# A change to a kernel

A Trainium2 kernel in raw Bass for eight cores. Each change is traced through the code before it is run; then its result is given, and at the end why.

## The reference

~~~python
import jax, jax.numpy as jnp
from jax import lax
import numpy as np
D_MODEL = 1024
BATCH = 8
SEQ = 4096
DEPTH = 2
CTX_LEN = 256
GRID_W = 64
HEAD_DIM = 64
D_FF = ((8 * D_MODEL // 3 + 127) // 128) * 128
D_LRU = D_MODEL // 2
N_LRU_HEADS = D_LRU // HEAD_DIM
D_GMLP = D_MODEL // 4
N_GMLP_GROUPS = D_GMLP // HEAD_DIM
GMLP_CHUNK = 128
D_FNET = D_MODEL // 4
N_FNET_GROUPS = D_FNET // HEAD_DIM
D_MIX = D_LRU + D_GMLP + D_FNET
D_IN = 2 * D_LRU + 2 * D_GMLP + D_FNET
CONV_W = 4
LRU_C = 8.0
N_MOD = 9
EPS = 1e-6
kernel_name = "hybrid_rglru_gmlp_fnet_macaron_dit"
def rmsnorm(x, g):
    xf = x.astype(jnp.float32)
    y = xf * lax.rsqrt(jnp.mean(xf * xf, axis=-1, keepdims=True) + EPS)
    return (y * g.astype(jnp.float32)).astype(x.dtype)
def adaln(c_vec, w, b):
    m = jax.nn.silu(c_vec) @ w + b
    return m.reshape(m.shape[:-1] + (1, N_MOD, D_MODEL))
def sincos_2d(rows, d):
    r, col = jnp.meshgrid(jnp.arange(rows, dtype=jnp.float32),
                          jnp.arange(GRID_W, dtype=jnp.float32), indexing="ij")
    q = d // 4
    freqs = 1.0 / (10000.0 ** (jnp.arange(q, dtype=jnp.float32) / q))
    er = r.reshape(-1, 1) * freqs
    ec = col.reshape(-1, 1) * freqs
    return jnp.concatenate([jnp.sin(er), jnp.cos(er), jnp.sin(ec), jnp.cos(ec)], axis=-1)
def ffn_sublayer(h, mod, k0, g, w_gu, w_down):
    shift, scale, gate = mod[..., k0, :], mod[..., k0 + 1, :], mod[..., k0 + 2, :]
    n = rmsnorm(h, g) * (1 + scale) + shift
    gt, up = jnp.split(n @ w_gu, 2, axis=-1)
    return h + 0.5 * gate * ((jax.nn.silu(gt) * up) @ w_down)
def mix_in(h, mod, g, w_in):
    n = rmsnorm(h, g) * (1 + mod[..., 4, :]) + mod[..., 3, :]
    z = n @ w_in
    return jnp.split(z, [D_LRU, 2 * D_LRU, 2 * D_LRU + D_GMLP, 2 * D_LRU + 2 * D_GMLP], axis=-1)
def centred_conv(x, w, b):
    L = x.shape[1]
    left = CONV_W // 2
    right = CONV_W - 1 - left
    xp = jnp.pad(x, ((0, 0), (left, right), (0, 0)))
    return b + sum(xp[:, k:k + L] * w[k] for k in range(CONV_W))
def _lin_combine(e1, e2):
    a1, b1 = e1
    a2, b2 = e2
    return a1 * a2, a2 * b1 + b2
def rglru_direction(xc, w_g, b_g, lam, h0, reverse):
    B_, L, _ = xc.shape
    xh = xc.reshape(B_, L, N_LRU_HEADS, HEAD_DIM)
    gates = jnp.einsum("blhi,ghij->gblhj", xh, w_g).reshape(2, B_, L, D_LRU) + b_g[:, None, None, :]
    gates = gates.astype(jnp.float32)
    r = jax.nn.sigmoid(gates[0])
    i = jax.nn.sigmoid(gates[1])
    log_a = -LRU_C * r * jax.nn.softplus(-lam.astype(jnp.float32))
    a = jnp.exp(log_a)
    b = jnp.sqrt(-jnp.expm1(2.0 * log_a)) * i * xc.astype(jnp.float32)
    if h0 is not None:
        edge = -1 if reverse else 0
        b = b.at[:, edge].add(a[:, edge] * h0)
    _, h = lax.associative_scan(_lin_combine, (a, b), axis=1, reverse=reverse)
    final = h[:, 0] if reverse else h[:, -1]
    return h, final
def lru_branch(xa, conv_w, conv_b, w_gates, b_gates, lam, h0):
    xc = centred_conv(xa, conv_w, conv_b)
    hf, sf = rglru_direction(xc, w_gates[0], b_gates[0], lam[0], None if h0 is None else h0[0], False)
    hb, sb = rglru_direction(xc, w_gates[1], b_gates[1], lam[1], None if h0 is None else h0[1], True)
    return hf + hb, jnp.stack([sf, sb])
def gmlp_chunk(u, v, ws, bs):
    B_, L, _ = v.shape
    vc = v.reshape(B_, L // GMLP_CHUNK, GMLP_CHUNK, N_GMLP_GROUPS, D_GMLP // N_GMLP_GROUPS)
    mixed = jnp.einsum("gpq,bcqgd->bcpgd", ws, vc) + bs.T[None, None, :, :, None]
    return u * mixed.reshape(B_, L, D_GMLP)
def fourier_mix(f):
    B_, L, _ = f.shape
    fg = f.reshape(B_, L, N_FNET_GROUPS, D_FNET // N_FNET_GROUPS).astype(jnp.float32)
    y = jnp.fft.fft2(fg, axes=(1, 3), norm="ortho").real
    return y.reshape(B_, L, D_FNET).astype(f.dtype)
def mix_out(h, mod, y_lru, ga, u, v, f, ws, bs, w_out):
    y_a = y_lru.astype(h.dtype) * jax.nn.gelu(ga)
    y_b = gmlp_chunk(jax.nn.gelu(u), jax.nn.gelu(v), ws, bs)
    y_c = fourier_mix(f)
    y = jnp.concatenate([y_a, y_b, y_c], axis=-1) @ w_out
    return h + mod[..., 5, :] * y
def setup_inputs(seed: int = 0) -> dict:
    key = jax.random.key(seed)
    ks = jax.random.split(key, 20)
    def nrm(k, shape, scale):
        return scale * jax.random.normal(k, shape, jnp.float32)
    x = nrm(ks[0], (BATCH, SEQ, D_MODEL), 1.0)
    c = nrm(ks[1], (BATCH, D_MODEL), 1.0)
    ctx = nrm(ks[2], (BATCH, CTX_LEN, D_MODEL), 1.0)
    c_ctx = nrm(ks[3], (D_MODEL,), 1.0)
    w_mod = nrm(ks[4], (DEPTH, D_MODEL, N_MOD * D_MODEL), 0.5 * D_MODEL ** -0.5)
    b_mod = nrm(ks[5], (DEPTH, N_MOD * D_MODEL), 0.02)
    norm_g = 1.0 + nrm(ks[6], (DEPTH, 3, D_MODEL), 0.02)
    ffn_w_gu = nrm(ks[7], (DEPTH, 2, D_MODEL, 2 * D_FF), D_MODEL ** -0.5)
    ffn_w_down = nrm(ks[8], (DEPTH, 2, D_FF, D_MODEL), D_FF ** -0.5)
    w_in = nrm(ks[9], (DEPTH, D_MODEL, D_IN), D_MODEL ** -0.5)
    w_out = nrm(ks[10], (DEPTH, D_MIX, D_MODEL), D_MIX ** -0.5)
    conv_w = nrm(ks[11], (DEPTH, CONV_W, D_LRU), CONV_W ** -0.5)
    conv_b = nrm(ks[12], (DEPTH, D_LRU), 0.02)
    lru_w_gates = nrm(ks[13], (DEPTH, 2, 2, N_LRU_HEADS, HEAD_DIM, HEAD_DIM), HEAD_DIM ** -0.5)
    lru_b_gates = nrm(ks[14], (DEPTH, 2, 2, D_LRU), 0.02)
    a_c = jax.random.uniform(ks[15], (DEPTH, 2, D_LRU), jnp.float32, 0.9, 0.999)
    a = a_c ** (1.0 / LRU_C)
    lru_lambda = jnp.log(a) - jnp.log1p(-a)
    gmlp_ws = nrm(ks[16], (DEPTH, N_GMLP_GROUPS, GMLP_CHUNK, GMLP_CHUNK), GMLP_CHUNK ** -0.5)
    gmlp_bs = 1.0 + nrm(ks[17], (DEPTH, N_GMLP_GROUPS, GMLP_CHUNK), 0.02)
    final_norm_g = 1.0 + nrm(ks[18], (D_MODEL,), 0.02)
    return {"x": x, "c": c, "ctx": ctx, "c_ctx": c_ctx, "w_mod": w_mod, "b_mod": b_mod,
            "norm_g": norm_g, "ffn_w_gu": ffn_w_gu, "ffn_w_down": ffn_w_down,
            "w_in": w_in, "w_out": w_out, "conv_w": conv_w, "conv_b": conv_b,
            "lru_w_gates": lru_w_gates, "lru_b_gates": lru_b_gates, "lru_lambda": lru_lambda,
            "gmlp_ws": gmlp_ws, "gmlp_bs": gmlp_bs, "final_norm_g": final_norm_g}
def reference(x, c, ctx, c_ctx, w_mod, b_mod, norm_g, ffn_w_gu, ffn_w_down, w_in, w_out,
              conv_w, conv_b, lru_w_gates, lru_b_gates, lru_lambda, gmlp_ws, gmlp_bs,
              final_norm_g):
    rows = x.shape[1] // GRID_W
    h = x + sincos_2d(rows, D_MODEL).astype(x.dtype)[None]
    hc = ctx
    for l in range(DEPTH):
        last = l == DEPTH - 1
        mod = adaln(c, w_mod[l], b_mod[l])
        mod_c = adaln(c_ctx, w_mod[l], b_mod[l])
        h = ffn_sublayer(h, mod, 0, norm_g[l, 0], ffn_w_gu[l, 0], ffn_w_down[l, 0])
        hc = ffn_sublayer(hc, mod_c, 0, norm_g[l, 0], ffn_w_gu[l, 0], ffn_w_down[l, 0])
        xa_c, ga_c, u_c, v_c, f_c = mix_in(hc, mod_c, norm_g[l, 1], w_in[l])
        y_lru_c, state_c = lru_branch(xa_c, conv_w[l], conv_b[l], lru_w_gates[l],
                                      lru_b_gates[l], lru_lambda[l], None)
        xa, ga, u, v, f = mix_in(h, mod, norm_g[l, 1], w_in[l])
        y_lru, _ = lru_branch(xa, conv_w[l], conv_b[l], lru_w_gates[l],
                              lru_b_gates[l], lru_lambda[l], state_c)
        h = mix_out(h, mod, y_lru, ga, u, v, f, gmlp_ws[l], gmlp_bs[l], w_out[l])
        h = ffn_sublayer(h, mod, 6, norm_g[l, 2], ffn_w_gu[l, 1], ffn_w_down[l, 1])
        if not last:
            hc = mix_out(hc, mod_c, y_lru_c, ga_c, u_c, v_c, f_c, gmlp_ws[l], gmlp_bs[l], w_out[l])
            hc = ffn_sublayer(hc, mod_c, 6, norm_g[l, 2], ffn_w_gu[l, 1], ffn_w_down[l, 1])
    return rmsnorm(h, final_norm_g)
~~~

## The kernel

This version passes the check below. Parts that the changes do not touch are left out, as marked.

~~~python
import collections
import contextlib
import math
import numpy as np
import ml_dtypes
import concourse.bass as bass
import concourse.mybir as mybir
from concourse.bass_utils import run_bass_kernel_spmd
F32 = mybir.dt.float32
BF16 = mybir.dt.bfloat16
ALU = mybir.AluOpType
AF = mybir.ActivationFunctionType
D = 1024
KC = 8
FF = 2816
JC = 22
L = 4096
CTX = 256
# ... lines 19 to 32 left out
    def view(self, off, shape, dtype):
        esz = 4 if dtype == F32 else 2
        n = int(np.prod(shape))
        nb = (n * esz + 31) // 32 * 32
        o4 = off // 4
        v = self.t[0:128, o4:o4 + nb // 4]
        if dtype != F32:
            v = v.bitcast(dtype)
        v = v[:, 0:n]
        if len(shape) == 2:
            v = v.rearrange("p (a b) -> p a b", b=shape[1])
        elif len(shape) == 3:
            v = v.rearrange("p (a b c) -> p a b c", b=shape[1], c=shape[2])
        elif len(shape) == 4:
            v = v.rearrange("p (a b c d) -> p a b c d", b=shape[1], c=shape[2], d=shape[3])
        return v
# ... lines 49 to 104 left out
def build_consts():
# ... lines 106 to 111 left out
        for im in range(2):
# ... lines 113 to 121 left out
    DG = np.zeros((128, 12, 128), np.float32)
# ... lines 123 to 128 left out
    DG = DG.reshape(128, 12 * 128).astype(bf)
    n2 = np.arange(256, dtype=np.int64)
# ... lines 131 to 157 left out
        self.e, self.S, self.passed = e, S, {}
    def wait_ge(self, name, count):
        if self.passed.get(name, 0) < count:
            self.passed[name] = count
            self.e.wait_ge(self.S[name], count)
    def each(self, pairs):
        most = {}
        for name, count in pairs:
            most[name] = max(count, most.get(name, 0))
        for name, count in most.items():
            self.wait_ge(name, count)
class Mem:
    def __init__(self, nc, stack):
        A = Arena(nc)
# ... lines 172 to 200 left out
        self.fS = dscr("fS", [L, 256])
# ... lines 202 to 221 left out
        self.h, self.NT, nt_off = [], [], []
# ... lines 223 to 230 left out
        self.ring = [A.alloc([2048], BF16)[0] for _ in range(RING)]
        self.sg = [A.alloc([512], BF16)[0] for _ in range(3)]
        self.tmp = [A.alloc([W], F32)[0] for _ in range(2)]
# ... lines 234 to 240 left out
        self.gaS, gaS_off = A.alloc([2, 2, W], BF16)
# ... lines 242 to 244 left out
        self.tm, _ = A.alloc([512], F32)
        self.yb = [A.alloc([512], BF16)[0] for _ in range(2)]
        self.hfL = [A.view(u_off, [W], F32), A.view(v_off, [W], F32)]
        self.ggaL = [A.view(f_off, [2, W], BF16)[:, i, :] for i in range(2)]
# ... lines 249 to 256 stand in the diff
        def S(name):
            o, w = SM[name]
            return self.sm[:, o:o + w]
        self.cv, self.cctxv, self.lamv, self.lrubv = S("c"), S("cctx"), S("lam"), S("lrub")
# ... lines 261 to 269 left out
    def scratch(self, name):
# ... lines 271 to 277 left out
        if k == "xaf":
            return self.XAf[name[1]]
        if k == "gaf":
# ... lines 281 to 288 stand in the diff
            return self.wgu_s[key[1]][key[2]], self.wgu_h[key[1], key[2]], 2048
        if k == "dn":
            sl = slice(1408 * key[3], 1408 * key[3] + 1408)
# ... lines 292 to 317 left out
def blocks_of(tok0, n):
# ... lines 319 to 321 left out
    return [i for i, (t0, m) in enumerate(LATB) if a < t0 + m and b > t0]
class Plan:
    def __init__(self, order):
        self.steps = []
        self.count = {}
        self.left = collections.defaultdict(list)
        self.there = collections.defaultdict(list)
        self.turn = collections.Counter()
        self.order = order
        self.seen = []
        self.slots = RING
        self.next_load = 0
        self.released = -1
        self.done = set()
        self.loads = {}
        self.slot_left = [[] for _ in range(RING)]
        self.loaded = set()
        self.stored = set()
    def step(self, kind, up=(), **f):
        f["kind"] = kind
        for u in up:
            alias, name, n = (u, u, 1) if isinstance(u, str) else u
            self.count[name] = self.count.get(name, 0) + n
            f[alias] = (name, self.count[name])
        self.steps.append(f)
        return f
    def next(self, what, n):
        i = self.turn[what]
        self.turn[what] = (i + 1) % n
# ... lines 351 to 356 left out
        return b, self.left["ps", b]
    def fill_ring(self):
        if self.order is None:
            return
        while self.next_load < len(self.order) and self.next_load - self.slots <= self.released:
            t, key = self.next_load, self.order[self.next_load]
            slot = t % self.slots
            k = key[0]
# ... lines 365 to 370 stand in the diff
                there = self.there[key] + (self.there[key + ("f",)] if k == "wo" else [])
                assert there, key
                st = self.step("tile", (("tile", f"tile{slot}", 16),), key=key, slot=slot, free=free, there=list(there))
            self.loaded.add(key)
            self.loads[t] = st["tile"]
            self.next_load += 1
    def acquire(self, key):
        t = len(self.seen)
        self.seen.append(key)
        slot = t % self.slots
        if self.order is not None:
            assert self.order[t] == key, (t, self.order[t], key)
            self.fill_ring()
            assert self.next_load > t, (t, key)
        tile = {"t": t, "slot": slot, "there": self.loads.get(t, (f"tile{slot}", 0)), "kept": []}
        if key in DIRECT and key not in self.stored:
            self.stored.add(key)
            st = self.step("tile_keep", (("kept", f"keep{slot}", 16),), key=key, slot=slot, tile=tile["there"])
            self.there[key] = [st["kept"]]
            tile["kept"] = [st["kept"]]
        return tile
    def release(self, tile, by):
        self.slot_left[tile["slot"]] = [by] + tile["kept"]
        self.done.add(tile["t"])
        while self.released + 1 in self.done:
            self.released += 1
        self.fill_ring()
DIRECT = ({("gu", 0, j) for j in range(JC)} | {("dn", 0, m, hh) for m in range(KC) for hh in range(2)}
          | {("wi", 0, t) for t in range(6)})
def make_plan(order):
    P = Plan(order)
    left, there = P.left, P.there
    st = {"lay": 0}
    tiles = {}
    def tile_of(key):
        if key not in tiles:
# ... lines 407 to 412 left out
        bank, free = P.aux()
# ... lines 414 to 452 left out
        there[key] = [s["kept"]]
# ... lines 454 to 457 left out
    def load_h(sb, slot, src, parts=((0, 4), (4, 8))):
# ... lines 459 to 468 left out
    def store_h(sb, slot, dst, m0, m1, skip_ctx=False):
# ... lines 470 to 518 left out
    def nrm_step(sb, slot, m, l, which, nx, eng, which_segs=None):
# ... lines 520 to 522 left out
        done = "nrm_p" if eng == "pool" else "nrm_a"
# ... lines 524 to 538 left out
    def norm_steps(sb, slot, l, which, nx, eng):
        out = [lambda: stat_step(sb)]
        for m in range(KC):
            e = eng if eng != "mix" else ("pool" if m % 2 else "act")
            out.append(lambda m=m, e=e: nrm_step(sb, slot, m, l, which, nx, e))
        return out
# ... lines 545 to 555 left out
        b0, free0 = P.bank()
        b1, free1 = P.bank()
# ... lines 558 to 567 left out
    def gu_units(sb, idx, nx, lead=None):
# ... lines 569 to 572 left out
        rest = [si for si in range(ns) if si != first]
# ... lines 574 to 579 left out
        bank, free = P.bank()
# ... lines 581 to 608 left out
        bank, free = P.bank()
        done = "xa" if dst[0] == "xa" else "gelu"
# ... lines 611 to 619 left out
        bank, free = P.bank()
        done = "f" if dst == "f" else "gelu"
# ... lines 622 to 628 left out
    def mix_xa(sb, l, n2):
        ns = len(sb["subs"])
        def unit(t, cc, si):
            c = 2 * t + cc
            b = xa_base(sb, si)
            n = sb["subs"][si][1]
            sb["xa_at", c] = mix_col(sb, n2, ("wi", l, t), cc, si, cc == 1 and si == ns - 1, ("xa", c, b, b + n), left["xa", c])
        return [lambda t=t, cc=cc, si=si: unit(t, cc, si) for t in range(2) for cc in range(2) for si in range(ns)]
# ... lines 637 to 676 left out
    def gmlp_steps(sb, l):
        skip = l == DEPTH - 1
        def unit(si, j):
            off, n, tok, _ = sb["subs"][si]
            bank, free = P.aux()
            q = P.next("yb", 2)
            s = P.step("gmlp", ("gm", "gm_add", "gm_mul"), l=l, j=j, sub=sb["subs"][si], bank=bank, free=free, q=q,
                       v=[sb["v_at", c] for c in range(off // 128, (off + n) // 128)], u=sb["u_at", j, si],
                       tm_free=left["tm"], yb_free=left["yb", q], ws=setup["ws"])
            left["ps", bank] = [s["gm_add"]]
            left["tm"] = [s["gm_mul"]]
            left["v"] = [s["gm"]]
            left["u"] = [s["gm_mul"]]
            d = P.step("store_gmlp", (("kept", f"yb_st{q}", 16),), j=j, tok=tok, n=n, q=q, at=s["gm_mul"])
            left["yb", q] = [d["kept"]]
            for k in blocks_of(tok, n):
                there["ybg", k] = there["ybg", k][-3:] + [d["kept"]]
        return [lambda si=si, j=j: unit(si, j) for si in range(len(sb["subs"])) if not (sb["subs"][si][3] == 1 and skip)
                for j in range(2)]
# ... lines 696 to 869 left out
    def lru_pre(jobs):
        return [jobs[0]["load_b"], jobs[1]["load_b"], jobs[0]["load"], jobs[1]["load"], jobs[0]["load2"], jobs[1]["load2"]]
    def lru_skewed(jobs):
        out = []
        n = len(jobs)
        out += jobs[0]["gates"] + [jobs[0]["decay"]]
        for k in range(n):
            g = jobs[k + 1]["gates"] if k + 1 < n else []
            nx = jobs[k + 2] if k + 2 < n else None
            out += g[:1]
            if nx:
                out += [nx["load_b"], nx["load"]]
            out += g[1:] + [jobs[k]["root"], jobs[k]["fin"]]
            if k + 1 < n:
                out.append(jobs[k + 1]["decay"])
# ... lines 885 to 913 stand in the diff
            eo_at[0] = s["fa_eo"]
# ... lines 915 to 923 stand in the diff
                    steps.append(lambda r=r, im=im, j=j: unit(r, im, j))
        return steps
    eo_at = [None]
# ... lines 927 to 929 left out
    def mirror(src, at, j, k0):
# ... lines 931 to 933 left out
        tok = CTX + L - (k0 + 511)
        s = P.step("mirror", ("mirror",), src=src, q=q, a=a, at=at, free=left["sg", q])
# ... lines 936 to 939 left out
    def fourier_b(l, kb):
        def unit(j):
            tile = tile_of(("dg", l))
            bank, free = P.bank()
            tok = CTX + 512 * kb
            if kb < 3:
                q = P.next("ost", 3)
                s = P.step("fb", ("fb", "fb_cp"), kb=kb, j=j, tile=tile, bank=bank, free=free, eo=eo_at[0], q=q,
                           sg_free=left["sg", q])
                left["ps", bank] = [s["fb_cp"]]
                d = P.step("store_four", (("kept", f"fo_st{q}", 16),), q=q, j=j, tok=tok, at=s["fb_cp"])
                four_there(tok, 512, d["kept"])
                m = mirror(("sg", q), s["fb_cp"], j, 512 * kb)
                left["sg", q] = [d["kept"], m]
                return
            mid, free_mid = P.aux()
            out = "tm" if j == 0 else ("xcb", 0)
            s = P.step("fb3", ("fb", "fb_mid", ("fb_cp", "fb_cp", 2)), j=j, tile=tile, bank=bank, free=free, mid=mid,
                       free_mid=free_mid, eo=eo_at[0], out=out, out_free=left[out])
            left["ps", bank] = [s["fb_cp"]]
            left["ps", mid] = [s["fb_cp"]]
            if j == 1:
                let_go(("dg", l), s["fb_mid"])
            d = P.step("store_four3", (("kept", f"fm_st{j}", 16),), out=out, j=j, tok=tok, at=s["fb_cp"])
            four_there(tok, 513, d["kept"])
            m = mirror(out, s["fb_cp"], j, 512 * kb)
            left[out] = [d["kept"], m]
        return [lambda j=j: unit(j) for j in range(2)]
# ... lines 968 to 983 left out
    def load_y(sb, nx):
        for (off, n, tok, s_) in sb["segs"]:
            ks = blocks_of(tok, n)
            free = [p for m in range(4, 8) for p in left["nt", nx, m]]
            if s_ == 1:
                free = free + [p for m in range(4) for p in left["nt", nx, m]]
            s = P.step("load_y", (("there", "y_ld", 32),) + ((("ctx", "y_c", 16),) if s_ == 1 else ()), nx=nx, off=off, n=n,
                       tok=tok, ctx=s_ == 1, free=free, kept=[p for k in ks for p in there["ybg", k] + there["ybf", k]],
                       kept_c=[p for cc in range(4) for p in there["yc", cc]] if s_ == 1 else [])
            for m in range(4, 8):
                nt_at[nx][m] = [s["there"]]
            for m in range(4):
                nt_at[nx][m] = nt_at[nx][m] + ([s["ctx"]] if s_ == 1 else [])
    def wout_units(sb, slot, l, ny):
        ns = len(sb["subs"])
        def unit(m, si):
            key = ("wo", l, m // 2)
            tile = tile_of(key)
            bank, free = P.bank()
            s = P.step("wout", ("wout", "wo_res"), sub=sb["subs"][si], slot=slot, l=l, m=m, ny=ny, tile=tile, bank=bank,
                       free=free, nt=nt_there(ny), gv=mod_at[l, 5], at=sb["h_at", m])
            left["ps", bank] = [s["wo_res"]]
            nt_left(ny, s["wout"])
            if m % 2 and si == ns - 1:
                let_go(key, s["wout"])
            if si == ns - 1:
                sb["h_at", m] = [s["wo_res"]]
                sq_step(sb, slot, m)
        return [lambda t=t: [unit(m, si) for m in (2 * t, 2 * t + 1) for si in range(ns)] for t in range(KC // 2)]
    def spread(fns, a, b):
        n = len(fns)
        return [(a + (b - a) * (i + 0.5) / n, f) for i, f in enumerate(fns)]
    def run(units, *bgs):
        items = sorted([x for b in bgs for x in b], key=lambda x: x[0])
        n = len(units)
        k = 0
        for i, u in enumerate(units):
            u()
            while k < len(items) and items[k][0] * n <= i + 1:
                items[k][1]()
                k += 1
        for (_, f) in items[k:]:
            f()
# ... lines 1027 to 1057 left out
    n1 = 0
# ... lines 1059 to 1062 left out
    slot = 0
    for l in range(DEPTH):
# ... lines 1065 to 1067 left out
        desc = l == 1
        sbs = SBA[l]
        idxA, idxC = 2 * l, 2 * l + 1
        n2 = 1 - n1
# ... lines 1072 to 1077 left out
        for i, sb in enumerate(sbs):
            prev = sbs[i - 1] if i else None
# ... lines 1080 to 1090 left out
            jobs = []
            bg2 = []
            if prev is not None:
                late = l == 0 and i == 1
                bg1 = [(0.14, lambda: stat_step(prev))]
                bg1 += spread(norm_steps(prev, pslot, l, 1, n2, "mix")[1:], 0.72 if late else 0.2, 0.9 if late else 0.8)
# ... lines 1097 to 1105 left out
                rest = mix_rest(prev, l, n2)
# ... lines 1107 to 1112 left out
                cs, rng = conv_steps(prev, l, desc, i == 1, False)
# ... lines 1114 to 1128 left out
            if nxt is not None:
                src = "x" if l == 0 else "h"
# ... lines 1131 to 1138 left out
            if l == 0 and i == 0:
                bg2 += spread(mod_steps(0, 2, 3), 0.5, 0.95)
            run(units, bg2)
            bgd = []
            if nxt is not None:
                ns_ = norm_steps(nxt, pslot, l, 0, n1, "pool")
                bgd += [(0.1, ns_[0])] + spread(ns_[1:], 0.16, 0.9)
            if prev is not None:
                bgd += spread(lru_skewed(jobs), 0.0, 1.0)
            du = dn_units(sb, slot, l, 0, idxA, True, "noctx" if last_l else True)
            run(with_pump(du, every), bgd)
            slot = 1 - slot
        lsb = sbs[-1]
        lslot = 1 - slot
# ... lines 1153 to 1164 stand in the diff
        sets = [(set0, setx), (set_h(lslot, 0), set_h(lslot, 1))]
        jobs = []
# ... lines 1167 to 1195 stand in the diff
            nn = sbc[i + 2] if i + 2 < len(sbc) else None
            prev = sbc[i - 1] if i else None
            nextA = SBA[l + 1][0] if nxt is None and not last_l else None
            units = gu_units(sb, idxC, n1, lead=((1, 4) if i == 0 else None))
            bg = []
            def second_jobs(blk):
                return [lru_job(l, cc, tok, n, cc % 2, [(dC, tok, n, [set0, set_c][cc % 2], 0, False)], "y", (n2, off))
                        for (off, n, tok, s) in blk["segs"] for cc in range(4)]
            if prev is not None and last_l:
                fs_ = final_steps(prev, nslot)
                bg += [(0.03, fs_[0])] + spread(fs_[1:], 0.08, 0.3)
            if i == 0 and nxt is not None:
                jobs = second_jobs(nxt)
                bg += spread(lru_pre(jobs) + lru_skewed(jobs), 0.0, 0.6)
                bg.append((0.05, lambda: load_y(nxt, n2)))
# ... lines 1211 to 1216 left out
            if nn is not None:
                jobs = second_jobs(nn)
# ... lines 1219 to 1241 left out
def tensor_program(e, S, P, M):
    w = Once(e, S)
    for s in P.steps:
        kind = s["kind"]
        if kind == "gu":
# ... lines 1247 to 1252 left out
            for kc in range(KC):
                mm = e.matmul(M.PS[s["b0"]][:, 0:n], ap[:, kc * 256:kc * 256 + 128], x[:, kc, off:off + n],
                              start=(kc == 0), stop=(kc == KC - 1))
            mm.then_inc(S["gate"], 1)
            w.each(s["free1"])
            for kc in range(KC):
                mm = e.matmul(M.PS[s["b1"]][:, 0:n], ap[:, kc * 256 + 128:kc * 256 + 256], x[:, kc, off:off + n],
                              start=(kc == 0), stop=(kc == KC - 1))
            mm.then_inc(S["up"], 1)
        elif kind == "dn":
# ... lines 1263 to 1265 left out
            for (tile, hh, a, b, hid) in s["parts"]:
                w.wait_ge(*tile["there"])
                w.wait_ge(*hid)
                ap = M.ring[tile["slot"]]
                for jj in range(a, b):
                    j = 11 * hh + jj
                    mm = e.matmul(ps[:, 0:n], ap[:, jj * 128:jj * 128 + 128], M.hid[:, j, off:off + n],
                                  start=(j == 0), stop=(j == JC - 1))
            mm.then_inc(S["dn"], 1)
        elif kind == "mix_col":
# ... lines 1276 to 1281 left out
            for kc in range(KC):
                mm = e.matmul(M.PS[s["bank"]][:, 0:n], ap[:, kc * 256 + cc * 128:kc * 256 + cc * 128 + 128],
                              M.NT[s["n2"]][:, kc, off:off + n], start=(kc == 0), stop=(kc == KC - 1))
            mm.then_inc(S["mix"], 1)
        elif kind == "mix_tok":
# ... lines 1287 to 1291 left out
            for kc in range(KC):
                mm = e.matmul(M.PS[s["bank"]][:, 0:256], M.NT[s["n2"]][:, kc, ch * 128:ch * 128 + 128],
                              ap[:, kc * 256:kc * 256 + 256], start=(kc == 0), stop=(kc == KC - 1))
            mm.then_inc(S["mix"], 1)
        elif kind == "wout":
# ... lines 1297 to 1302 left out
            for kc in range(KC):
                mm = e.matmul(M.PS[s["bank"]][:, 0:n], ap[:, kc * 256 + (m % 2) * 128:kc * 256 + (m % 2) * 128 + 128],
                              M.NT[s["ny"]][:, kc, off:off + n], start=(kc == 0), stop=(kc == KC - 1))
            mm.then_inc(S["wout"], 1)
        elif kind == "gates":
# ... lines 1308 to 1312 left out
            e.matmul(M.PS[s["br"]][:, 0:m], M.wg[:, d, 0, cc, :], x, start=True, stop=True).then_inc(S["gt"], 1)
            w.each(s["free_i"])
            e.matmul(M.PS[s["bi"]][:, 0:m], M.wg[:, d, 1, cc, :], x, start=True, stop=True).then_inc(S["gt"], 1)
        elif kind == "gmlp":
# ... lines 1317 to 1320 left out
            for c in range(n // 128):
                for gg in range(2):
                    g = 2 * s["j"] + gg
                    mm = e.matmul(M.PS[s["bank"]][gg * 64:(gg + 1) * 64, c * 128:(c + 1) * 128],
                                  M.vS[:, off // 128 + c, g * 64:(g + 1) * 64], M.wsT[:, g, :], start=True, stop=True)
            mm.then_inc(S["gm"], 1)
        elif kind == "stat":
            w.wait_ge(*s["accb"])
            for (off, n, tok, c), b, free in zip(s["sb"]["subs"], s["banks"], s["frees"]):
                w.each(free)
                e.matmul(M.PS[b][:, 0:n], M.ones_mat, M.accb[:, off:off + n], start=True, stop=True).then_inc(S["stat_mm"], 1)
        elif kind == "sq_pe":
            w.wait_ge(*s["sqr"])
            x = M.tmp[s["q"]].bitcast(BF16)
            for (off, n, tok, c), b in zip(s["sb"]["subs"], s["banks"]):
                mm = e.matmul(M.PS[b][:, 0:n], M.ones_mat, x[:, off:off + n], start=(s["m"] == 0), stop=(s["m"] == KC - 1))
            mm.then_inc(S["sq_mm"], 1)
        elif kind == "mod":
# ... lines 1339 to 1343 left out
            for jj in range(2):
                for kc in range(KC):
                    mm = e.matmul(ps[:, 2 * jj:2 * jj + 2], ap[:, kc * 256 + jj * 128:kc * 256 + jj * 128 + 128],
                                  M.SC[:, kc, :], start=(kc == 0), stop=(kc == KC - 1))
            mm.then_inc(S["mod_mm"], 1)
        elif kind == "fold_in":
            ap = M.ring[s["tile"]["slot"]]
            w.wait_ge(*s["cs"])
            w.wait_ge(*s["tile"]["there"])
            w.each(s["free"])
            for k in range(2):
                for blk in range(2):
                    kc = 4 * s["half"] + 2 * s["sub"] + k
                    mm = e.matmul(M.PS[s["bank"]][:, k * 256 + blk * 128:k * 256 + blk * 128 + 128],
                                  ap[:, blk * 1024 + kc * 128:blk * 1024 + kc * 128 + 128], M.CSt[:, 0, :], start=True, stop=True)
            mm.then_inc(S["fold_mm"], 1)
        elif kind == "fold_out":
            ap = M.ring[s["tile"]["slot"]]
            c0 = s["blk"] * 1024 + s["q"] * 512
            w.wait_ge(*s["cs"])
            w.wait_ge(*s["tile"]["there"])
# ... lines 1365 to 1381 stand in the diff
            j = s["j"]
            kb = 3 if kind == "fb3" else s["kb"]
            w.wait_ge(*s["tile"]["there"])
# ... lines 1385 to 1387 left out
            for r in range(4):
                th = THETAS.index((r * kb) % 8)
                for im in range(2):
                    mm = e.matmul(M.PS[s["bank"]][:, 0:512], dg[:, 2 * th + im, :],
                                  M.EO[:, (r * 2 + im) * 4 + j * 2 + kb % 2, :], start=(k == 0), stop=(k == 7))
                    k += 1
            mm.then_inc(S["fb"], 1)
            if kind == "fb3":
                w.each(s["free_mid"])
                for r in range(4):
                    th = THETAS.index((4 * r) % 8)
                    mm = e.matmul(M.PS[s["mid"]][:, 0:1], dg[:, 2 * th, :], M.EO[:, (r * 2) * 4 + j * 2, 0:1],
                                  start=(r == 0), stop=(r == 3))
                mm.then_inc(S["fb_mid"], 1)
        elif kind == "cf":
# ... lines 1403 to 1408 left out
            for a in range(2):
                f = M.tmp[a].bitcast(BF16)[:, 0:512].rearrange("p (i s) -> p i s", s=256)
                for i in range(2):
                    mm = e.matmul(M.PS[s["bank"]][:, 0:256], f[:, i, j * 128:j * 128 + 128], cl[:, a, i, :],
                                  start=(k == 0), stop=(k == 3))
                    k += 1
            mm.then_inc(S["cf"], 1)
def scalar_program(e, S, P, M):
    w = Once(e, S)
    for s in P.steps:
        kind = s["kind"]
        if kind == "gu":
# ... lines 1421 to 1423 left out
            e.activation(M.sg[s["q"]][:, 0:n], M.PS[s["b0"]][:, 0:n], AF.Silu).then_inc(S["silu"], 1)
# ... lines 1425 to 1435 left out
        elif kind == "stat" or kind == "rstd_pe":
# ... lines 1437 to 1440 left out
            for i, ((off, n, tok, c), b) in enumerate(zip(subs, s["banks"])):
                if kind == "stat":
                    w.wait_ge("stat_mm", s["stat_mm"][1] - len(subs) + 1 + i)
                else:
                    w.wait_ge(*s["mm"])
# ... lines 1446 to 1458 left out
        elif kind == "mix_col" and s["dst"][0] != "xa":
            n = s["sub"][1]
            dst = s["dst"]
            w.wait_ge(*s["mix"])
# ... lines 1463 to 1467 left out
            e.activation(out, M.PS[s["bank"]][:, 0:n], AF.Gelu_apprx_tanh).then_inc(S["gelu"], 1)
        elif kind == "mix_tok" and s["dst"] == "v":
            w.wait_ge(*s["mix"])
            w.each(s["dst_free"])
            e.activation(M.vS[:, s["ch"], :], M.PS[s["bank"]][:, 0:256], AF.Gelu_apprx_tanh).then_inc(S["gelu"], 1)
# ... lines 1473 to 1493 left out
        elif kind == "fa":
            w.wait_ge(*s["fa_odd"])
            w.each(s["tmp_free"])
            e.activation(M.tmp[s["q"]][:, 0:512], M.PS[s["b0"]][:, 0:512], AF.Copy).then_inc(S["fa_cp"], 1)
        elif kind == "fb":
            w.wait_ge(*s["fb"])
            w.each(s["sg_free"])
            e.activation(M.sg[s["q"]], M.PS[s["bank"]][:, 0:512], AF.Copy).then_inc(S["fb_cp"], 1)
        elif kind == "fb3":
# ... lines 1503 to 1505 left out
            e.activation(o[:, 0:512], M.PS[s["bank"]][:, 0:512], AF.Copy).then_inc(S["fb_cp"], 1)
            w.wait_ge(*s["fb_mid"])
            e.activation(o[:, 512:513], M.PS[s["mid"]][:, 0:1], AF.Copy).then_inc(S["fb_cp"], 1)
        elif kind == "cf":
            w.wait_ge(*s["cf"])
            w.each(s["yb_free"])
            e.activation(M.yb[s["q"]][:, 0:256], M.PS[s["bank"]][:, 0:256], AF.Copy).then_inc(S["cf_cp"], 1)
        elif kind == "fold_in" or kind == "fold_out":
# ... lines 1514 to 1516 left out
            e.activation(M.tmb[:, c:c + 512], M.PS[s["bank"]][:, 0:512], AF.Copy).then_inc(S["fold_cp"], 1)
# ... lines 1518 to 1527 left out
def vector_program(e, S, P, M):
    w = Once(e, S)
    for s in P.steps:
        kind = s["kind"]
# ... lines 1532 to 1537 left out
        elif kind == "dn":
# ... lines 1539 to 1544 left out
            e.scalar_tensor_tensor(hv, M.PS[s["bank"]][:, 0:n], M.GV[:, s["l"], c, s["which"], m:m + 1], hv,
                                   ALU.mult, ALU.add).then_inc(S["resid"], 1)
        elif kind == "wout":
# ... lines 1548 to 1553 left out
            e.scalar_tensor_tensor(hv, M.PS[s["bank"]][:, 0:n], M.GV[:, s["l"], c, 1, m:m + 1], hv,
                                   ALU.mult, ALU.add).then_inc(S["wo_res"], 1)
# ... lines 1556 to 1664 left out
                e.tensor_tensor(M.EO[:, i, :], M.PS[s["b1"]][:, 0:512], M.tmp[s["q"]][:, 0:512],
                                ALU.subtract if odd else ALU.add).then_inc(S["fa_eo"], 1)
# ... lines 1667 to 1673 left out
        elif kind == "cf_prep":
# ... lines 1675 to 1679 left out
            for i in range(2):
                src = M.fO[:, i, :].rearrange("p (g s) -> p g s", s=64)
                for a, (lo, hi) in enumerate(((0, 33), (33, 64))):
                    f = M.tmp[a].bitcast(BF16)[:, 0:512].rearrange("p (i s) -> p i s", s=256)
                    e.tensor_copy(f[:, i, :].rearrange("p (g s) -> p g s", s=64)[:, :, lo:hi],
                                  src[:, :, lo:hi]).then_inc(S["cf_prep"], 1)
        elif kind == "mod":
# ... lines 1687 to 1690 left out
            e.tensor_tensor(M.MOD[:, l, 2 * t:2 * t + 2, :], M.PS[s["bank"]][:, 0:4].rearrange("p (j s) -> p j s", s=2),
                            M.bmv[:, l, 2 * t:2 * t + 2].unsqueeze(2).to_broadcast([128, 2, 2]), ALU.add).then_inc(S["mod_v"], 1)
            if t % 4 == 3 and k % 3 > 0:
                w.wait_ge("mod_v", s["mod_v"][1] - 2)
                wh = k // 3
                for c in range(2):
                    if k % 3 == 1:
                        e.scalar_tensor_tensor(M.AV[:, l, c, wh, :], M.MOD[:, l, 8 * k:8 * k + 8, c], 1.0, M.ngv[:, l, wh, :],
                                               ALU.add, ALU.mult).then_inc(S["mod_v"], 1)
# ... lines 1700 to 1707 left out
        elif kind == "setup_lru":
            x, z, z2, p = (M.sp_t[:, i, :] for i in range(4))
            w.wait_ge(*s["lru_a"])
            e.tensor_scalar(z, x, 2.0, None, ALU.add).then_inc(S["lru_c"], 1)
# ... lines 1712 to 1719 left out
            for cf in (1.0 / 13, 1.0 / 11, 1.0 / 9, 1.0 / 7, 1.0 / 5, 1.0 / 3, 1.0):
# ... lines 1721 to 1723 left out
                e.tensor_scalar(p, p, float(cf), None, ALU.add).then_inc(S["lru_c"], 1)
# ... lines 1725 to 1729 left out
            e.scalar_tensor_tensor(p, p, 2.0, x, ALU.mult, ALU.add).then_inc(S["lru_c"], 1)
# ... lines 1731 to 1733 left out
def gpsimd_program(e, S, P, M):
    w = Once(e, S)
    for s in P.steps:
        kind = s["kind"]
        if kind == "sq":
# ... lines 1739 to 1744 left out
            e.tensor_tensor(out[:, 0:wd], M.acc[:, 0:wd], M.tmp[s["q"]][:, 0:wd], ALU.add).then_inc(S["sqa"], 1)
# ... lines 1746 to 1751 left out
                ins = e.tensor_scalar(M.NT[s["nx"]][:, m, off:off + n], M.tmp[s["q"]][:, off:off + n],
                                      M.AV[:, l, c, which, m:m + 1], M.MOD[:, l, 24 * which + m, c:c + 1], ALU.mult, ALU.add)
# ... lines 1754 to 1759 left out
        elif kind == "lru_y":
            n, c = s["n"], s["col"]
            sb, ga = M.scratch(s["row"])[:, c:c + n], M.ggaL[s["q"]][:, 0:n]
            w.wait_ge(*s["sum"])
            w.wait_ge(*s["ga"])
# ... lines 1765 to 1770 left out
            e.tensor_tensor(out, sb, ga, ALU.mult).then_inc(S["lru_y"], 1)
        elif kind == "tile_cast":
            key = s["key"]
            if key[0] == "mod":
                src, n = M.wmod_h[key[1], key[2]], 2048
            elif key[0] == "winf":
                src, n = M.winf_h[key[1]], 2048
            elif key[0] == "woutf":
                src, n = M.woutf_h[key[1]], 2048
            else:
                _, src, n = M.weights(key)
            w.each(s["free"])
            e.dma_start(out=M.ring[s["slot"]][:, 0:n], in_=src).then_inc(S[f"cast{s['slot']}"], 16)
        elif kind == "convert":
            key = s["key"]
            w.each(s["free"])
            if key[0] == "wo":
                out, src = M.wout_s[key[1]][key[2]][:, 0:1536], M.wout_h[key[1], key[2]]
            else:
                out, src, _ = M.weights(key)
            e.dma_start(out=out, in_=src).then_inc(S[f"conv_w{s['lane']}"], 16)
# ... lines 1792 to 1796 left out
def sync_program(e, S, P, M):
    w = Once(e, S)
    for s in P.steps:
        kind = s["kind"]
        if kind == "tile":
            key = s["key"]
            if key[0] == "c0":
                src, n = M.C0[key[2]], 2048
            elif key[0] == "dg":
                src, n = M.DG, 1536
            else:
                src, _, n = M.weights(key)
            w.each(s["there"])
            w.each(s["free"])
            e.dma_start(out=M.ring[s["slot"]][:, 0:n], in_=src).then_inc(S[f"tile{s['slot']}"], 16)
        elif kind == "tile_keep":
            dst, _, n = M.weights(s["key"])
            w.wait_ge(*s["tile"])
            e.dma_start(out=dst, in_=M.ring[s["slot"]][:, 0:n]).then_inc(S[f"keep{s['slot']}"], 16)
        elif kind == "load_h":
# ... lines 1817 to 1819 left out
            for (off, n, tok, c) in s["sb"]["segs"]:
                if s["src"] == "x":
                    src = M.ctxT[m0:m1] if c == 1 else M.xT[m0:m1, :, tok - CTX:tok - CTX + n]
                else:
                    src = M.hT[m0:m1, :, tok:tok + n]
                e.dma_start(out=M.h[slot][:, m0:m1, off:off + n],
                            in_=src.rearrange("m p t -> p m t")).then_inc(S[f"h_ld{slot}{m0}"], 16)
# ... lines 1827 to 1835 left out
                            in_=M.h[s["slot"]][:, m0:m1, off:off + n]).then_inc(S[s["sem"]], 16)
# ... lines 1837 to 1874 left out
        elif kind == "store_hf":
            tok, n, c = s["tok"], s["n"], s["c"]
            w.wait_ge(*s["at"])
            e.dma_start(out=M.hf_d[s["cc"], :, tok:tok + n], in_=M.scratch(s["row"])[:, c:c + n]).then_inc(S[s["sem"]], 16)
# ... lines 1879 to 1891 stand in the diff
            e.dma_start(out=M.ybf[s["j"], :, tok:tok + 512], in_=M.sg[q]).then_inc(S[f"fo_st{q}"], 16)
        elif kind == "store_mirror":
            q, tok, m = s["q"], s["tok"], s["m"]
# ... lines 1895 to 1904 left out
        elif kind == "load_y":
# ... lines 1906 to 1932 left out
    for slot in range(2):
        for m0 in range(0, KC, 2):
            w.wait_ge(f"out{slot}{m0}", P.count[f"out{slot}{m0}"])
def build(debug=False):
    order = make_plan(None).seen
    P = make_plan(order)
    nc = bass.Bass("TRN2", target_bir_lowering=False)
    stack = contextlib.ExitStack()
    M = Mem(nc, stack)
    sems = contextlib.ExitStack()
    S = {name: sems.enter_context(nc.semaphore(name)) for name in P.count}
# ... lines 1944 to 2010 left out
~~~

## The check

Each version is built for the chip and then run in the instruction-level simulator with its race detector on. The run must end, and the outputs must be finite and agree with the reference within bounds. A version can fail by a data race, a semaphore race, a deadlock, NaN or inf, wrong values, a read of memory that it has not written, or a refusal by the build. The simulator fills memory that was never written with NaN and refuses most reads of bytes that still belong to an earlier tile.

## Change 1, to the kernel above

~~~diff
--- before.py
+++ after.py
@@ -249,8 +249,6 @@
         self.XAf = [A.view(XA_off, [W], F32), A.view(XA_off + 2 * XAW * 2, [W], F32)]
         self.gaf = A.view(gaS_off, [W], F32)
         self.EO = A.view(hid_off, [32, 512], BF16)
-        self.Ft = [[A.view(nt_off[x] + 4096 * q, [8, 256], BF16) for q in range(3)] for x in range(2)]
-        self.FtM = A.view(gaS_off, [8, 256], BF16)
         self.NTf = [A.view(nt_off[x], [4, W], F32) for x in range(2)]
         self.tmb = self.tm.bitcast(BF16)
         self.PS = [stack.enter_context(nc.psum_tensor(f"ps{i}", [128, 512], F32)) for i in range(8)]
@@ -281,8 +279,6 @@
             return self.gaf
         assert k == "acc"
         return self.acc
-    def ft(self, nx, where):
-        return self.FtM if where == 3 else self.Ft[nx][where]
     def weights(self, key):
         k = key[0]
         if k == "gu":
@@ -365,6 +361,9 @@
             free = self.slot_left[slot]
             if k in ("mod", "winf", "woutf") or (key in DIRECT and key not in self.loaded):
                 st = self.step("tile_cast", (("tile", f"cast{slot}", 16),), key=key, slot=slot, free=free)
+            elif k == "ft":
+                st = self.step("tile_ft", (("tile", f"tile{slot}", 32),), r=key[2], slot=slot, free=free,
+                               there=[p for i in range(L // 128) for p in self.there["fS", i]])
             elif k in ("c0", "dg"):
                 st = self.step("tile", (("tile", f"tile{slot}", 16),), key=key, slot=slot, free=free, there=[])
             else:
@@ -885,29 +884,20 @@
             if nx:
                 out.append(nx["load2"])
         return out
-    ft_at = {}
-    def ft_homes(nx, where):
-        if where == 3:
-            return [("ga", 0), ("ga", 1)]
-        return [("nt", nx, m) for m in range(8 * where // 3, -(-8 * (where + 1) // 3))]
-    def ft_load(q, nx, where):
-        s = P.step("load_ft", (("there", f"ft_ld{where}", 16),), qc=q, nx=nx, where=where,
-                   free=[p for b in ft_homes(nx, where) for p in left[b]],
-                   kept=[p for i in range(8 * q, 8 * q + 8) for p in there["fS", i]])
-        ft_at[q] = (nx, where, s["there"])
-    def fourier_a(l, qorder):
+    def fourier_a(l):
         steps = []
         box = {}
         def unit(r, im, j):
             t = 2 * (2 * r + im)
+            if im == 0 and j == 0:
+                box["f"] = P.acquire(("ft", l, r))
             if j == 0:
                 box["a"], box["b"] = P.acquire(("c0", l, t)), P.acquire(("c0", l, t + 1))
             b0, free0 = P.bank()
             b1, free1 = P.bank()
             q = P.next("tmp", 2)
             s = P.step("fa", ("fa_odd", "fa_even", "fa_cp", ("fa_eo", "fa_eo", 2)), r=r, im=im, j=j, ta=box["a"], tb=box["b"],
-                       b0=b0, b1=b1, free0=free0, free1=free1, q=q, tmp_free=left["tmp", q], qorder=qorder,
-                       ft={qc: ft_at[qc] for qc in qorder})
+                       b0=b0, b1=b1, free0=free0, free1=free1, q=q, tmp_free=left["tmp", q], ft=box["f"])
             left["ps", b0] = [s["fa_cp"]]
             left["ps", b1] = [s["fa_eo"]]
             left["tmp", q] = [s["fa_eo"]]
@@ -915,9 +905,8 @@
             if j == 1:
                 P.release(box["a"], s["fa_odd"])
                 P.release(box["b"], s["fa_even"])
-            for qc in qorder:
-                for b in ft_homes(ft_at[qc][0], ft_at[qc][1]):
-                    left[b] = [s["fa_even"]]
+                if im == 1:
+                    P.release(box["f"], s["fa_even"])
         for r in range(4):
             for im in range(2):
                 for j in range(2):
@@ -1153,12 +1142,11 @@
         sbc = SBC[l]
         c0sb = sbc[0]
         load_h(c0sb, slot, "h")
-        ny, nx = n1, n2
         rest5 = mix_rest(lsb, l, n1)
         cs, rngA = conv_steps(lsb, l, desc, False, True)
         nsteps = norm_steps(lsb, lslot, l, 1, n1, "mix")
-        run(rest["f"] + rest["ga0"] + rest["u"], [(0.1, nsteps[0])], spread(nsteps[1:], 0.15, 0.6))
-        run(rest5["f"] + mix_xa(lsb, l, n1))
+        run(rest["f"] + rest["ga0"] + rest["ga1"], [(0.1, nsteps[0])], spread(nsteps[1:], 0.15, 0.6))
+        run(mix_xa(lsb, l, n1) + rest5["f"])
         (tokA, mA), = rngA
         (offC, nC, tokC, _), = [g for g in c0sb["segs"] if g[3] == 0]
         setx = [("h", lslot, 6), ("h", lslot, 7), ("acc",)]
@@ -1167,29 +1155,18 @@
         for cc in range(4):
             sA, sC = sets[cc % 2]
             jobs.append(lru_job(l, cc, tokA, mA, cc % 2, [(dA, tokA, mA, sA, 0, False), (dC, tokC, nC, sC, 0, False)],
-                                "turn", (ny, offC)))
-        lsteps = lru_pre(jobs) + lru_skewed(jobs)
-        qorder = [0, 1, 2, 3] if not desc else [3, 2, 1, 0]
-        run(rest["ga1"] + rest["v"], spread(cs, 0.0, 1.0))
-        for w_, qc in enumerate(qorder[0:3]):
-            ft_load(qc, n2, w_)
-        gp = gmlp_steps(prev, l)
-        nls = 10
-        run(rest5["ga0"] + rest5["ga1"] + [lambda: None] + rest5["u"] + rest5["v"],
-            spread(gp, 0.0, 0.55), spread(lsteps[:nls], 0.1, 1.0))
-        ft_load(qorder[3], n2, 3)
-        gl = gmlp_steps(lsb, l)
-        lsteps = lsteps[nls:]
-        na_ = int(len(lsteps) * 0.66)
-        run(fourier_a(l, qorder), spread(gl, 0.0, 0.3), spread(lsteps[:na_], 0.0, 1.0))
-        run(fourier_b(l, 0) + fourier_b(l, 1), spread(lsteps[na_:], 0.0, 1.0))
-        load_y(c0sb, ny)
-        fb2 = fourier_b(l, 2) + fourier_b(l, 3)
-        fb2[0]()
-        run(wout_units(c0sb, slot, l, ny))
-        nst = norm_steps(c0sb, slot, l, 2, nx, "mix")
-        run(fb2[1:], [(0.2, nst[0])], spread(nst[1:], 0.3, 1.0))
-        n1, n2 = nx, ny
+                                "turn", (n1, offC)))
+        run(rest5["ga0"] + rest5["ga1"], spread(cs, 0.0, 1.0), spread(lru_pre(jobs), 0.6, 1.0))
+        lsteps = lru_skewed(jobs)
+        k4, k5 = int(0.14 * len(lsteps)), int(0.74 * len(lsteps))
+        run(rest5["u"] + rest5["v"], spread(lsteps[:k4], 0.0, 1.0))
+        run(fourier_a(l), spread(gmlp_steps(lsb, l), 0.0, 0.3), spread(lsteps[k4:k5], 0.0, 1.0))
+        run(fourier_b(l, 0) + fourier_b(l, 1), spread(lsteps[k5:], 0.0, 1.0))
+        load_y(c0sb, n1)
+        run(rest["u"] + fourier_b(l, 2))
+        run(wout_units(c0sb, slot, l, n1))
+        nst = norm_steps(c0sb, slot, l, 2, n1, "mix")
+        run(rest["v"] + fourier_b(l, 3) + gmlp_steps(prev, l), [(0.3, nst[0])], spread(nst[1:], 0.35, 1.0))
         for i, sb in enumerate(sbc):
             nslot = 1 - slot
             nxt = sbc[i + 1] if i + 1 < len(sbc) else None
@@ -1365,17 +1342,17 @@
             w.each(s["free"])
             e.matmul(M.PS[s["bank"]][:, 0:512], M.CSt[:, 1, :], ap[:, c0:c0 + 512], start=True, stop=True).then_inc(S["fold_mm"], 1)
         elif kind == "fa":
-            j, order = s["j"], s["qorder"]
-            for rr, tile, b, free, done in ((s["r"] + 4, s["ta"], s["b0"], s["free0"], "fa_odd"),
-                                            (s["r"], s["tb"], s["b1"], s["free1"], "fa_even")):
+            j = s["j"]
+            f = M.ring[s["ft"]["slot"]].rearrange("p (q e k) -> p q e k", q=4, e=2)
+            w.wait_ge(*s["ft"]["there"])
+            for odd, tile, b, free, done in ((1, s["ta"], s["b0"], s["free0"], "fa_odd"),
+                                             (0, s["tb"], s["b1"], s["free1"], "fa_even")):
                 ap = M.ring[tile["slot"]]
                 w.wait_ge(*tile["there"])
                 w.each(free)
-                for qc in order:
-                    nx, where, loaded = s["ft"][qc]
-                    w.wait_ge(*loaded)
-                    mm = e.matmul(M.PS[b][:, 0:512], M.ft(nx, where)[:, rr, j * 128:j * 128 + 128],
-                                  ap[:, qc * 512:qc * 512 + 512], start=(qc == order[0]), stop=(qc == order[3]))
+                for qc in range(4):
+                    mm = e.matmul(M.PS[b][:, 0:512], f[:, qc, odd, j * 128:j * 128 + 128],
+                                  ap[:, qc * 512:qc * 512 + 512], start=(qc == 0), stop=(qc == 3))
                 mm.then_inc(S[done], 1)
         elif kind == "fb" or kind == "fb3":
             dg = M.ring[s["tile"]["slot"]][:, 0:1536].rearrange("p (a b) -> p a b", b=128)
@@ -1879,13 +1856,13 @@
         elif kind == "store_yc":
             w.wait_ge(*s["at"])
             e.dma_start(out=M.ycd[s["cc"]], in_=M.ggaL[s["q"]][:, 0:s["n"]]).then_inc(S[f"yc_st{s['q']}"], 16)
-        elif kind == "load_ft":
-            qc = s["qc"]
-            w.each(s["kept"])
-            w.each(s["free"])
-            e.dma_start(out=M.ft(s["nx"], s["where"]).rearrange("p r k -> p (r k)"),
-                        in_=M.fS[1024 * qc:1024 * qc + 1024, :].rearrange("(p r) k -> p (r k)", r=8)
-                        ).then_inc(S[f"ft_ld{s['where']}"], 16)
+        elif kind == "tile_ft":
+            src = M.fS.rearrange("(q p r) k -> p q r k", q=4, r=8)
+            out = M.ring[s["slot"]].rearrange("p (q e k) -> p q e k", q=4, e=2)
+            w.each(s["there"])
+            w.each(s["free"])
+            for odd in range(2):
+                e.dma_start(out=out[:, :, odd, :], in_=src[:, :, s["r"] + 4 * odd, :]).then_inc(S[f"tile{s['slot']}"], 16)
         elif kind == "store_four":
             q, tok = s["q"], s["tok"]
             w.wait_ge(*s["at"])
~~~

### Trace

1. The hunks, in order.
 - `Mem`: `Ft`, `FtM` and `ft()` go; these were views over NT and `gaS`.
 - `fill_ring`: a new kind `ft` makes step `tile_ft`, +32 on `tile{slot}`, with `there` gathered from `self.there["fS", i]`, i = 0..31.
 - `fourier_a`: one ring tile `("ft", l, r)` is acquired per r and released after im = 1, j = 1.
 - Schedule: `ny`/`nx` and the swap of n1 and n2 go; `rest["u"]`, `rest["v"]` and `gmlp_steps(prev)` move behind `load_y`; `rest5["f"]` now follows `mix_xa`.
 - PE `fa`: the stationary operand comes from the ring slot, viewed as (q, e, k).
 - SP: `load_ft` is replaced by `tile_ft`, two DMAs of 16 each.

2. Shape of the new tile. The slot holds 2048 bf16 elements: 4 × 2 × 256 = 2048. The source `(q p r) k` has q = 4 and r = 8, so p = 128 and 4·128·8 = 4096 = L. The old read took partition p, row `rr` = r + 4 for the odd half, from rows 1024·qc + 8p + rr. The new one takes `src[:, :, s["r"] + 4 * odd, :]` into e = odd, and the matmul reads `f[:, qc, odd, j*128...]`. With r = 3, odd = 1 this is row 7 in both versions. DRAM and SBUF sides both have dim 0 as p. The indices agree, and each PSUM group now has start at qc 0 and stop at qc 3.

3. Can the two DMAs on `tile{slot}` satisfy the wait early? The step counts 32 and PE waits for the cumulative total, so both must land completely; the Trainium skill's DMA page warns about partial counts when two DMAs share a semaphore, but the total can be reached only when both are finished. The earlier count of that slot was awaited by the consumer named in `free`. This closes.

4. Ring occupancy in `fourier_a`. With ft at index T, the c0 tiles are T+1..T+4, and `released` stays at T−1 until all are done. Loading T+4 needs `T+4 - slots <= T-1`, so RING must be at least 5. The value of RING is in the omitted lines.

5. Ring occupancy around `dg`. `let_go(("dg", l), ...)` stands only in `fb3` with j = 1. With dg at T, the new order is `rest["u"]` (T+1), four `wo` tiles (T+2..T+5), then `rest["v"]` (T+6), all before `fourier_b(l, 3)`. Loading T+6 needs T+6 − RING ≤ T−1, so RING must be at least 7; otherwise `assert self.next_load > t` fires at build. The old order had only dg plus four wo tiles, which asks for 5. So a version that builds has RING of 7 or more. Seven slots are 28 KiB, and beside h (48 KiB), hid (33 KiB) and NT (24 KiB) that is plausible.

6. Who writes fS before `tile_ft` reads it? The tile sequence before `fourier_a` is: xa0, xa1 from `mix_xa`, then the f tile (call it F), then ga0 = F+1, ga1 = F+2, u = F+3, v = F+4, then ft0 = F+5. `fill_ring` emits a load when `next_load - slots <= released`. With RING = 7, ft0 is emitted as soon as `released` reaches F−2, that is, at the release of xa0, while `mix_xa` is still running. With RING = 8 it is one tile earlier still.

7. What is in `there` at that moment? The list is a snapshot: `there=[p for i in range(L // 128) for p in self.there["fS", i]]`, evaluated when the step is made. `there` is a defaultdict, and this arm has no assertion such as `assert there, key`. The rows of `lsb` are stored only by `rest5["f"]`, whose units run after `mix_xa`. In layer 0 their lists are empty, so no wait for them is made; in layer 1 they can only hold earlier entries. Could a guard sit elsewhere in `fill_ring`? Its loop is printed from the while condition to `self.next_load += 1`, and none is there.

8. Could queue order save it? The `tile_ft` step precedes the lsb store steps in the plan, so an SP queue walking the plan issues the read before those stores. Even if the stores go out on another queue, nothing orders them. The Trainium skill's DMA page says that DMAs through one engine or queue are not ordered among themselves and that only the completion semaphore orders them. The old code recorded `kept` inside `ft_load`, called after all `rest5["f"]` units, so its snapshot was complete. The deferred reading has moved ahead of the writes.

9. The small-ring case, for completeness: with RING = 5 the load would follow F's release, yet step 5 then fails the assertion. Neither branch closes.

10. Other places. Dropping the n1/n2 swap is consistent: `load_y(c0sb, n1)`, `wout_units(..., n1)`, `norm_steps(..., n1)` and `gu_units(sb, idxC, n1)` agree, and prev's n2 is not overwritten before `rest["u"]` and `rest["v"]`. `gmlp_steps(prev)` runs after `load_y(c0sb)`; whether c0sb's tokens lie wholly in lsb depends on omitted tables. The u and v regions aliased by `hfL` rest on omitted `left` handling.

11. Weighing. The reads of ft0 cover all 4096 rows of fS while lsb's rows are not yet stored, and no semaphore joins them to the stores. Rows never written would bring NaN in layer 0, but the unordered DRAM read and write should be met by the race detector when the store goes out, before PE consumes the data. A build assertion is the alternative if RING is 5 or 6; a report of the unwritten read is another. The forecast is a data race on fS.

Verdict before the run: it fails with a data race (chance of passing: 10 in 100).

### Result

The version produced NaN or inf.

~~~text
NonfiniteError: fS has 16384 nan elements, 12.5%
~~~

## Trying a fix

Steps 6 and 7 found it. One `tile_ft` DMA reads 4·128·256 = 131072 elements of `fS`; 16384 are 12.5%, 64 of its 512 rows, hence likely 512 unstored rows over eight residues. `fill_ring` must hold `ft` back until `rest5["f"]` records its stores, whatever RING is.

~~~diff
--- before.py
+++ after.py
@@ -334,4 +334,5 @@
         self.loaded = set()
         self.stored = set()
+        self.f_in = set()
     def step(self, kind, up=(), **f):
         f["kind"] = kind
@@ -357,4 +358,6 @@
         while self.next_load < len(self.order) and self.next_load - self.slots <= self.released:
             t, key = self.next_load, self.order[self.next_load]
+            if key[0] == "ft" and key[1] not in self.f_in:
+                break
             slot = t % self.slots
             k = key[0]
@@ -1148,4 +1151,5 @@
         run(rest["f"] + rest["ga0"] + rest["ga1"], [(0.1, nsteps[0])], spread(nsteps[1:], 0.15, 0.6))
         run(mix_xa(lsb, l, n1) + rest5["f"])
+        P.f_in.add(l)
         (tokA, mA), = rngA
         (offC, nC, tokC, _), = [g for g in c0sb["segs"] if g[3] == 0]
~~~

Every `tile_ft` step is now made after all f units of its layer, so its list `there` holds this layer's stores, and SP meets those steps first. Earlier tiles are loaded as before, and the next `acquire` resumes the loading, so the assertion holds. The risk is a second fault behind the NaN: the aliases of u and v with `hfL`, or `load_y(c0sb, n1)` before `gmlp_steps(prev)`, both resting on left-out lines. A pass is likelier than not. Chance of passing: 77 in 100.

The patched version failed with a data race.

~~~text
RaceCondition: Single-core race (core 0)
WRITE(arena_43) without proper synchronization with prior op WRITE(arena_43) which is DVE instruction #938, but this WRITE is only synchronized with DVE instructions through #934. The current op is SDMA packets on HWDGE queue of SP (qSPDynamicHW) engines 0,1,2,3,4,5,6,7,8,9,10,11,12,13,14,15 (#505 on engine 0).
Prior Instruction I-42412 : DVE TensorScalarPtr out=[dt.float32@arena_43_set+42480:[[53208, 128], [1, 513]]] in=[dt.bfloat16@arena_43_set+94983:[[106416, 128], [1, 513]], dt.float32@arena_43_set+743:[[53208, 128], [1, 1]], dt.float32@arena_43_set+42480:[[53208, 128], [1, 513]]] op0=AluOpType.mult reverse0=False op1=AluOpType.add reverse1=False apply_transpose=False is_tensor_scalar_addr=False is_scalar_tensor_tensor=True is_tensor_tensor_scan=False negate_second_output=False  update:S[conv]++1
[cut]
~~~

### A second try, on top of the first

The NaN in `fS` is gone; a second fault that it hid now shows. The prior op is a DVE write of 513 floats at 42480, counted on `S[conv]`, instruction 938. The current op, an SP DMA that writes the arena, waits for DVE only through 934. Its own lines are cut; it is likely a load of `lru_pre(jobs)` into a buffer that `conv_steps` likely also uses. Change 1 spreads `cs` over 0.0 to 1.0 and `lru_pre(jobs)` over 0.6 to 1.0 of one `run`, so the first loads are planned, and their free counts taken, before the last conv steps. The old code ended the run with `cs` first. A repair can plan every load behind every conv step. Starting the spread at 1.0 does it, since each `cs` key lies below 1.0, and keeps the loads before `rest5["u"]`.

~~~diff
--- before.py
+++ after.py
@@ -1161,5 +1161,5 @@
             jobs.append(lru_job(l, cc, tokA, mA, cc % 2, [(dA, tokA, mA, sA, 0, False), (dC, tokC, nC, sC, 0, False)],
                                 "turn", (n1, offC)))
-        run(rest5["ga0"] + rest5["ga1"], spread(cs, 0.0, 1.0), spread(lru_pre(jobs), 0.6, 1.0))
+        run(rest5["ga0"] + rest5["ga1"], spread(cs, 0.0, 1.0), spread(lru_pre(jobs), 1.0, 1.0))
         lsteps = lru_skewed(jobs)
         k4, k5 = int(0.14 * len(lsteps)), int(0.74 * len(lsteps))
~~~

All `cs` keys are (i + 0.5)/n, below 1.0, and `run` sorts by key and keeps ties in order, so the six loads follow the last conv step and take its counts. The conv steps wait for nothing that these loads bring, so the SP queue cannot block them. What remains is that the racing DMA is not printed and the aliases of u and v with `hfL` and the late `gmlp_steps(prev)` are still untested. A pass is more likely than not. Chance of passing: 72 in 100.

The patched version passed the check.

The run confirms that the two patches together suffice; the patched version was not run on a chip. The second hunk was never run without the first. They cure both faults and keep the ring tile, giving up the early `ft` prefetch and the overlap of `lru_pre(jobs)` with the conv steps. The load named for the race, SP as the stores' queue and the conv waits are guesses at left-out lines. The `ft` arm still lacks an `assert` on `there`.

## Why change 1 failed

The deciding rule comes from the code: a dependency list copied when a step is made holds only what was planned before it. Before the change, `ft_load` was called after the run that holds `rest5["f"]`, so its `kept` list was complete.

The race most likely rests on the same rule; the load's own step is not printed, but planning the loads after the last conv step removed the race. A load's free list covers only the uses already recorded, so a load planned among the conv steps does not wait for those planned later. The old schedule ran all of `cs` before the run that held the loads, and that order protected the rows. Which row the two shared is not printed.

A chip could be harmed by the first fault too: by the Trainium skill's DMA page only a completion semaphore orders two DMAs, so the read could return whatever DRAM held before the stores (not run).

The trace in hindsight. Steps 6 to 8 reached the cause of the first fault. Step 11 failed in turning it into an outcome: "the unordered DRAM read and write should be met by the race detector when the store goes out, before PE consumes the data." It named "a report of the unwritten read" only as an alternative, although that is what happened. Step 8 itself put the read before the stores, and the check fills unwritten memory with NaN, so the first visible event is the read of `fS`, before there is a second access to pair with it.

Step 8's SP order for the stores rests on an unprinted store step; the missing wait does not need it. Step 11's alternative of a build assertion is refuted by the result, since the build finished. Step 11 is also false where it says that the reads of ft0 cover all 4096 rows of `fS`: the two DMAs take the rows with residues 0 and 4 modulo 8, which are 1024 rows. These still include rows of `lsb`, so the cause stands.

The trace missed the second fault. Step 10 reviewed the rest of the schedule but passed over the line that spreads `cs` and `lru_pre(jobs)` through one `run`, where the overlap of 0.0 to 1.0 with 0.6 to 1.0 is printed. The first try's forecast allowed for a second fault, but looked for it in the aliases and in `load_y`.

To carry over. When a load that reads a kernel-written DRAM buffer moves into a prefetching ring, check that its dependency list is gathered after every store whose data it must see has been planned; where the read comes first on unwritten rows of a float DRAM buffer, as here, expect NaN at that read before any race report. Make the same check wherever two spreads now share one `run`: a load planned among the steps that still use its buffer takes an incomplete free list.
